# Two-layer mixer trunk with a 32-expert routed feed-forward stage

A Trainium2 kernel in raw Bass, and a series of changes to it. Each change is traced through the code, then its result is given.

The kernel runs two layers, each a mixer followed by 32 routed experts, with one instruction stream per engine ordered only by semaphores. For each expert GpSimd builds `pick` and `share`, TensorE gathers rows and multiplies by weights streamed through a six-slot ring, ScalarE computes tanh and copies `shareT` and `yb` out of PSUM, and VectorE turns rows into `xe` and `hidT`. Each expert owns `UNITS` = 8 counts of the main semaphores: an expert with more than `TOK` = 32 rows runs seven extra passes in `Fori(0, MORE)`, and otherwise the `Else` branch adds `MORE` = 7 by `sem_inc`. Outside the experts, `Steps` counts VectorE instructions while they are traced, and `v.sync()` waits for `dve_step` to reach that count.

## The inputs

The reference program's inputs, by name, type and shape:

~~~text
x: float32 [1, 256, 1024]
p: float32 [2, 1, 256, 256]
rel_bias: float32 [32, 8]
mix_norm_g: float32 [2, 1024]
ffn_norm_g: float32 [2, 1024]
ple_norm_g: float32 [2, 1024]
ev_w_in: float32 [1, 1024, 3144]
ev_conv_w: float32 [1, 4, 512]
ev_conv_b: float32 [1, 512]
ev_lru_wa: float32 [1, 8, 64, 64]
ev_lru_ba: float32 [1, 512]
ev_lru_wx: float32 [1, 8, 64, 64]
ev_lru_bx: float32 [1, 512]
ev_lru_lambda: float32 [1, 512]
ev_q_norm_g: float32 [1, 64]
ev_k_norm_g: float32 [1, 64]
ev_w_out: float32 [1, 1024, 1024]
od_w_in: float32 [1, 1024, 6144]
od_gn_g: float32 [1, 2048]
od_w_out: float32 [1, 2048, 1024]
moe_w_group: float32 [2, 1024, 4]
moe_w_expert: float32 [2, 1024, 32]
moe_w_gate: float32 [2, 32, 1024, 512]
moe_w_up: float32 [2, 32, 1024, 512]
moe_w_down: float32 [2, 32, 512, 1024]
ple_w_up: float32 [2, 256, 1024]
ple_w_gate: float32 [2, 1024, 1024]
~~~

## The kernel

This version passes the check below. Parts that the changes do not touch are left out, as marked.

~~~python
from contextlib import ExitStack
import concourse.bass as bass
from concourse import mybir
ALU = mybir.AluOpType
ACT = mybir.ActivationFunctionType
F32 = mybir.dt.float32
I32 = mybir.dt.int32
AX = mybir.AxisListType.X
ds = bass.ds
P = 128
D = 1024
KD = D // P
S = 256
NT = S // P
BLK = 512
SLOT = KD * BLK
NSLOT = 6
NH = 8
HD = 64
CH = 64
TOPK = 64
NE = 32
NG = 4
EPG = NE // NG
FF = 512
KF = FF // P
PAIRS = 2 * S
TOK = 32
MORE = S // TOK - 1
UNITS = MORE + 1
QUARTERS = 4
QD = D // QUARTERS
VD = 256
EPS = 1e-6
GN_EPS = 1e-5
GELU_C = 0.7978845608028654
BANKS = 8
VECS = 82
KEPT = 4 * P + PAIRS + 2 * NE + EPG + NH + VECS
REL0 = S - 1
MASK = -1.0e30
TAKEN = -3.0e38
OUTSIDE = -1.0e38
# ... lines 44 to 53 left out
    def expert_blocks(self, l):
        self.moe.append(len(self.order) + 1)
        self.order += [f"up{l}"] + ["expert"] * (3 * NE)
    def number(self, name):
        return self.order.index(name)
ROTATED = ("rq0", "rq1", "rk0", "rk1")
GATE_LAG, BACK_LAG = 2, 4
HEAD_STEPS = NH + BACK_LAG
# ... lines 62 to 108 left out
def trunk(nc, x, ple_norm_g, ev_w_in, ev_w_out, od_w_in, od_w_out, moe_w_gate, moe_w_up, moe_w_down, ple_w_up,
          ple_w_gate, l_kept, l_bias, l_index, l_lru, l_route, l_p, c_rope, c_decay, out):
    loads = Loads()
    JOBS = pe_jobs()
    assert len(set(JOBS)) == len(JOBS)
    BANK, TURN = banks_of(JOBS)
    bias_scratch = nc.dram_tensor("bias_scratch", (NH, BLK), F32).ap()
    bias_copies = nc.dram_tensor("bias_copies", (P, NH * BLK), F32).ap()
    with ExitStack() as ctx:
        def sb(name, shape, dt=F32):
            return ctx.enter_context(nc.sbuf_tensor(name, shape, dt))
        def sem(name):
            return ctx.enter_context(nc.semaphore(name))
# ... lines 122 to 129 left out
        ident, before, ones, headmean = (cmain[:, i * P:(i + 1) * P] for i in range(4))
        iota = cmain[:, 4 * P:4 * P + PAIRS]
        small = kept[:, 4 * P + PAIRS:KEPT - VECS]
        after32, ident32 = small[0:NE, 0:NE], small[0:NE, NE:2 * NE]
# ... lines 134 to 145 left out
        counts = sb("counts", [P, NE], I32)
        rk = sb("rk", [P, 2, NT, NE])
        wgt = sb("wgt", [P, 2, NT])
        lg = sb("lg", [P, NT, NG + NE])
# ... lines 150 to 154 left out
        ps = ctx.enter_context(nc.psum_tensor("ps", [P, BANKS, 512], F32))
        def view(off, *dims, base=arena):
            n = 1
            for d in dims:
                n *= d
            assert base is not arena or off + n <= 18720, off + n
            v = base[:, off:off + n]
            names = "abcd"[:len(dims)]
            if len(dims) == 1:
                return v
            return v.rearrange(f"p ({' '.join(names)}) -> p {' '.join(names)}", **dict(zip(names, dims)))
        xT2 = xT[:, :, :].rearrange("p k s -> p (k s)")
        def slot(n, k, cols):
            return ring[:, n % NSLOT, :].rearrange("p (k n) -> p k n", k=k, n=cols) if k * cols == SLOT \
                else ring[:, n % NSLOT, 0:k * cols].rearrange("p (k n) -> p k n", k=k)
        R = 0
# ... lines 171 to 201 left out
        rota = view(0, 2, 2, 512, base=xn)
        ple, pleg = view(0, NT, D), view(2048, D)
        squares = view(3072, 4, 512)
        sig, sigp = view(5120, 2, 512), view(6144, 2, 512)
        o = 7168
        th = view(o, 2, P); o += 256
        hid = view(o, P // KF, KF); o += 128
        hidT = view(o, KF, TOK); o += 128
        xturn = view(o, KD, TOK); o += 256
        xe = view(o, KD, TOK); o += 256
        xmore = view(o, KD, TOK); o += 256
        pick = view(o, NT, TOK); o += 64
        apart = view(o, NT, TOK); o += 64
        pick_more = view(o, NT, TOK); o += 64
        share = view(o, NT, TOK); o += 64
        share_more = view(o, NT, TOK); o += 64
        shareT = view(o, S); o += 256
        yb = view(o, QD); o += 256
        gT = view(o, KD, TOK); o += 256
        dgain = view(18720 - KD * P, KD, P)
        landed = [sem(f"landed{i}") for i in range(NSLOT)]
        bank_full = [sem(f"bank_full{i}") for i in range(BANKS)]
        bank_free = [sem(f"bank_free{i}") for i in range(BANKS)]
        h_loaded = [sem(f"h_loaded{t}") for t in range(NT)]
        const_loaded, table_loaded, pT_loaded = sem("const_loaded"), sem("table_loaded"), sem("pT_loaded")
        bias_stored, bias_copied, bias_loaded = sem("bias_stored"), sem("bias_copied"), sem("bias_loaded")
        ikw_loaded = sem("ikw_loaded")
        odd_loaded, route_loaded = sem("odd_loaded"), sem("route_loaded")
        pleg_loaded = sem("pleg_loaded")
        lruw_loaded = sem("lruw_loaded")
        stored = sem("stored")
        dve_step, act_step = sem("dve_step"), sem("act_step")
        sumsq_ready = sem("sumsq_ready")
        ms_ready = sem("ms_ready")
        rstd_ready = sem("rstd_ready")
        ple_ms_ready, ple_rstd_ready = sem("ple_ms_ready"), sem("ple_rstd_ready")
        xn_ready = sem("xn_ready")
        relu_ready, relu_used = sem("relu_ready"), sem("relu_used")
        mask_ready, bias_masked = sem("mask_ready"), sem("bias_masked")
        qms_ready, qstd_ready, qk_normed = sem("qms_ready"), sem("qstd_ready"), sem("qk_normed")
        bank_read = sem("bank_read")
        lamexp_ready, lamabs_ready = sem("lamexp_ready"), sem("lamabs_ready")
        pads_zero = sem("pads_zero")
        conv_ready = sem("conv_ready")
        z_ready, az_ready = sem("z_ready"), sem("az_ready")
        gelu_in, gelu_tanh = sem("gelu_in"), sem("gelu_tanh")
        usq_ready, uroot_ready = sem("usq_ready"), sem("uroot_ready")
        ya_ready = sem("ya_ready")
        max_ready, exp_ready, probs_ready = sem("max_ready"), sem("exp_ready"), sem("probs_ready")
        h_ready = sem("h_ready")
        rlog_ready, rexp_ready = sem("rlog_ready"), sem("rexp_ready")
        assign_ready = sem("assign_ready")
        info_ready, rk_ready, wgt_ready = sem("info_ready"), sem("rk_ready"), sem("wgt_ready")
        dgain_ready = sem("dgain_ready")
        apart_ready, pick_begun, pick_ready, share_ready = (sem("apart_ready"), sem("pick_begun"), sem("pick_ready"),
                                                            sem("share_ready"))
        picked_full, gu_full, share_full, y_full = (sem("picked_full"), sem("gu_full"), sem("share_full"), sem("y_full"))
        tanh_done, share_taken, y_taken = sem("tanh_done"), sem("share_taken"), sem("y_taken")
        xturn_done, xe_ready, gated_done, hid_done, hidT_ready = (sem("xturn_done"), sem("xe_ready"), sem("gated_done"),
                                                                  sem("hid_done"), sem("hidT_ready"))
        more_ready = sem("more_ready")
        sig_ready, sig_used = sem("sig_ready"), sem("sig_used")
        rot_parts, rot_ready = sem("rot_parts"), sem("rot_ready")
        inner_ready = sem("inner_ready")
        gn_ready, gn_root = sem("gn_ready"), sem("gn_root")
        gtanh_ready, gtanh_used, ret_y_ready = sem("gtanh_ready"), sem("gtanh_used"), sem("ret_y_ready")
        ro_ready = sem("ro_ready")
        def bank(name):
            return ps[:, BANK[name], :]
        def full(eng, name):
            eng.wait_ge(bank_full[BANK[name]], TURN[name])
        def emptied(name, ins):
            ins.then_inc(bank_free[BANK[name]], 1)
        def taken(eng, name):
            eng.wait_ge(bank_free[BANK[name]], TURN[name])
        def units(l, e):
            return UNITS * (NE * l + 1) + e * UNITS
        class Steps:
            def __init__(self, eng, sem):
                self.eng, self.sem, self.n = eng, sem, 0
            def __call__(self, ins):
                self.n += 1
                ins.then_inc(self.sem, 1)
            def sync(self):
                self.eng.wait_ge(self.sem, self.n)
        def bc(ap, axis, shape):
            return ap.unsqueeze(axis).to_broadcast(shape)
        even = ev_w_in[0].rearrange("(k p) n -> p k n", p=P)
        oddw = od_w_in[0].rearrange("(k p) n -> p k n", p=P)
        COL = {"xa": 0, "ga": 512, "q": 1024, "k": 1536, "v": 2048, "iq": 2560}
# ... lines 292 to 294 left out
        RELEASE = {"iq": "iq1", "q": "q1", "xa": "xa1", "k": "k1", "ga": "ga1", "v": "v1", "out0": "out_11",
# ... lines 296 to 299 left out
        for c in range(2):
            RELEASE[f"rq{c}"], RELEASE[f"rk{c}"] = f"rq{c}_1", f"rk{c}_1"
        block = ctx.enter_context(nc.Block())
        @block.sync
        def _(sync):
            def source(name):
# ... lines 306 to 315 left out
                if name.startswith("rout"):
                    k0 = 4 * int(name[4])
                    return slot(0, 4, D), od_w_out[0].rearrange("(k p) n -> p k n", p=P)[:, k0:k0 + 4, :]
                c0 = {"rq": 0, "rk": D, "rv": 2 * D, "rg": 4 * D}[name[:2]] + BLK * int(name[2])
                return slot(0, KD, BLK), oddw[:, :, c0:c0 + BLK]
            def slot_free(n):
# ... lines 322 to 331 left out
            def plain(n):
                slot_free(n)
                dst, src = source(loads.order[n])
                k, cols = dst.shape[1], dst.shape[2]
                sync.dma_start(slot(n, k, cols), src).then_inc(landed[n % NSLOT], 16)
            def expert(l, n, kind, e):
                w = (eg, eu, ed)[kind][l]
                dst = slot(n, KD, BLK) if kind < 2 else slot(n, KF, D)
                sync.dma_start(dst.unsqueeze(1), w[:, ds(e, 1), :, :]).then_inc(landed[n % NSLOT], 16)
            for t in range(NT):
                sync.dma_start(h[:, t, :], x[0, t * P:(t + 1) * P, :]).then_inc(h_loaded[t], 16)
# ... lines 343 to 380 left out
        def _(pe):
            next_job = [0]
            def begin(name):
                j = next_job[0]
                assert JOBS[j] == name, (JOBS[j], name)
                next_job[0] += 1
                if TURN[name] > 1:
                    pe.wait_ge(bank_free[BANK[name]], TURN[name] - 1)
                return bank(name)
            def end(name, ins):
                ins.then_inc(bank_full[BANK[name]], 1)
            def arrived(name):
                n = loads.number(name)
                pe.wait_ge(landed[n % NSLOT], 16 * (n // NSLOT + 1))
                return n
            def transposes(name, sources, base=0):
                b = begin(name)
                for i, src in enumerate(sources):
                    ins = nc.tensor.transpose(b[:, i * P:(i + 1) * P], src, ident)
                end(name, ins)
# ... lines 401 to 416 left out
            def rows(name, lhs, blocks, kper, tiles=range(NT)):
                part = held_rows(name, tiles, kper)
                for i, blk in enumerate(blocks):
                    part(lhs, blk, i * kper, kper * len(blocks))
# ... lines 421 to 436 left out
            def norm_transposes(name, count, src):
                for c in range(4):
                    if c == 0:
                        pe.wait_ge(*count)
                    transposes(f"{name}_{c}", [src[:, t, k * P:(k + 1) * P] for k in (2 * c, 2 * c + 1)
                                               for t in range(NT)])
# ... lines 443 to 473 left out
            def head_means(names, srcs):
                for i, (name, src) in enumerate(zip(names, srcs)):
                    b = begin(name)
                    taken(pe, src)
                    end(name, nc.tensor.matmul(b, headmean, sq[:, i, :], start=True, stop=True))
# ... lines 479 to 527 left out
            for s in (picked_full, gu_full, share_full, y_full):
                pe.sem_inc(s, UNITS)
            def moe(l):
                pe.wait_ge(pT_loaded, 16)
                def embed(t):
                    rows(f"up{l}", lambda k, t: pT[:, l, k, t * P:(t + 1) * P], [f"up{l}"], 2, (t,))
# ... lines 534 to 550 left out
                embed(1)
                none = bc(small[TOK:2 * TOK, 0:2 * NE], 1, [TOK, KD, 2 * NE])
                for q in (1, 2, 0, 3):
                    b = begin(f"acc{l}_{q}")
# ... lines 555 to 557 left out
                A = assign[:, 2].rearrange("p t g e -> p t (g e)")
# ... lines 559 to 564 left out
                def gather(which):
                    for t in range(NT):
                        for q in range(QUARTERS):
                            ins = nc.tensor.matmul(ps[TOK * q:TOK * q + TOK, 4, 0:QD], which[:, t, :],
                                                   xn_t[:, t, q * QD:(q + 1) * QD], start=t == 0, stop=t == NT - 1)
                    ins.then_inc(picked_full, 1)
                def gate_up(rows_, n):
                    w = [slot(m, KD, BLK).rearrange("p k (b h n) -> p k h b n", b=2, h=2) for m in (n, n + 1)]
                    for k in range(KD):
                        for i in range(4):
                            ins = nc.tensor.matmul(ps[TOK * i:TOK * i + TOK, 5, 0:2 * P].rearrange("p (b n) -> p b n", b=2),
                                                   rows_[:, k, :], w[i // 2][:, k, i % 2], start=k == 0, stop=k == KD - 1)
                    ins.then_inc(gu_full, 1)
                def turn_share(which):
                    for t in range(NT):
                        for q in range(QUARTERS):
                            ins = nc.tensor.matmul(ps[TOK * q:TOK * q + TOK, 6, t * P:(t + 1) * P], which[:, t, :], ident,
                                                   start=True, stop=True)
                    ins.then_inc(share_full, 1)
                def down(n):
                    wd = slot(n, KF, D)
                    for k in range(KF):
                        for q in range(QUARTERS):
                            ins = nc.tensor.matmul(ps[TOK * q:TOK * q + TOK, 7, 0:QD], hidT[:, k, :],
                                                   wd[:, k, q * QD:(q + 1) * QD], start=k == 0, stop=k == KF - 1)
                    ins.then_inc(y_full, 1)
                def combine(last):
                    for t in range(NT):
                        for q in range(QUARTERS):
                            ins = nc.tensor.matmul(ps[:, q, t * QD:(t + 1) * QD], shareT[TOK * q:TOK * q + TOK, t * P:(t + 1) * P],
                                                   yb[TOK * q:TOK * q + TOK, :], start=False, stop=last and t == NT - 1,
                                                   skip_group_check=True)
                            if last and t == NT - 1:
                                end(f"acc{l}_{q}", ins)
                def weights_landed(n, it):
                    pe.wait_ge(landed[n % NSLOT], 16 * (n // NSLOT + 1) + it * 16)
                def step(e, n, it, last=False):
                    u = units(l, e)
                    pe.wait_ge(xe_ready, u + 1)
                    for m in range(2):
                        weights_landed(n + m, it)
                    count = pe.value_load(counts[0:1, ds(e, 1)], min_val=0, max_val=S)
                    with pe.If(count > TOK):
                        with pe.Fori(0, MORE) as c:
                            pe.wait_ge(more_ready, MORE * NE * l + 1 + e * MORE + c)
                            gather(pick_more)
                            pe.wait_ge(xe_ready, u + 2 + c)
                            gate_up(xmore, n)
                            turn_share(share_more)
                            weights_landed(n + 2, it)
                            pe.wait_ge(hidT_ready, u + 1 + c)
                            down(n + 2)
                            pe.wait_ge(share_taken, u + 1 + c)
                            pe.wait_ge(y_taken, u + 1 + c)
                            combine(False)
                        pe.nop()
                    with pe.Else():
                        for s in (picked_full, gu_full, share_full, y_full):
                            pe.sem_inc(s, MORE)
                    gate_up(xe, n)
                    if not last:
                        pe.wait_ge(pick_ready, NE * l + 2 + e)
                        gather(pick)
                    pe.wait_ge(share_ready, NE * l + 1 + e)
                    turn_share(share)
                    weights_landed(n + 2, it)
                    pe.wait_ge(hidT_ready, u + UNITS)
                    down(n + 2)
                    pe.wait_ge(share_taken, u + UNITS)
                    pe.wait_ge(y_taken, u + UNITS)
                    combine(last)
                pe.wait_ge(info_ready, l + 1)
                pe.wait_ge(pick_ready, NE * l + 1)
                for name in (f"up{l}_11", f"count{l}", f"up{l}_01", f"up{l}_10"):
                    taken(pe, name)
                gather(pick)
                n0 = loads.moe[l]
                with pe.Fori(0, NE // 2 - 1) as it:
                    for u in range(2):
                        step(it * 2 + u, n0 + 3 * u, it)
                step(NE - 2, n0 + 3 * (NE - 2), 0)
                step(NE - 1, n0 + 3 * (NE - 1), 0, last=True)
# ... lines 647 to 654 left out
            def turn_rotated(i):
                for t in range(NT):
                    n = 2 * i + t
                    pe.wait_ge(rot_ready, n + 1)
                    transposes(f"{ROTATED[i]}T_{t}", [rotd[:, n % 2, j * P:(j + 1) * P] for j in range(4)])
# ... lines 660 to 702 left out
        def _(act):
            a = Steps(act, act_step)
            sc = nc.scalar
            def load(dst, src, s):
                act.dma_start(dst, src).then_inc(s, 16)
# ... lines 708 to 710 left out
            def norm(i, ready, tiles=range(NT)):
                for t in tiles:
                    act.wait_ge(*ready(t))
                    sc.activation(xn[:, t * D:(t + 1) * D], h[:, t, :], ACT.Square,
                                  accum_out=nrm[:, t:t + 1]).then_inc(sumsq_ready, 1)
            def copy_out(name, dst, src, scale=1.0):
                full(act, name)
                emptied(name, sc.activation(dst, src, ACT.Copy, scale=scale))
            def gained(name, g, c):
                full(act, name)
                for i in range(2):
                    ins = sc.activation(xT[:, 2 * c + i, :], bank(name)[:, i * S:(i + 1) * S], ACT.Identity,
                                        scale=g[:, 2 * c + i:2 * c + i + 1])
                emptied(name, ins)
# ... lines 725 to 740 left out
            def raw_and_square(name, which, i):
                full(act, name)
                a(sc.activation(qkT[:, which, 2 * i:2 * i + 2, :].rearrange("p m s -> p (m s)"), bank(name), ACT.Copy))
                emptied(name, sc.activation(sq[:, i, :], bank(name), ACT.Square))
# ... lines 745 to 755 left out
            def roots(first):
                for i in range(2):
                    act.wait_ge(qms_ready, first + i + 1)
                    sc.activation(rsq[:, i, :], rsq[:, i, :], ACT.Sqrt).then_inc(qstd_ready, 1)
# ... lines 760 to 799 left out
            for c in range(2):
                copy_out(f"pv{c}", ybT[:, 2 * c:2 * c + 2, :].rearrange("p m s -> p (m s)"), bank(f"pv{c}"))
            for s in (tanh_done, share_taken, y_taken):
                act.sem_inc(s, UNITS)
            def moe(l):
                norm(2 * l + 1, lambda t: (h_ready, NT * 3 * l + t + 1))
                for c in (1, 3):
                    gained(f"ffnT{l}_{c}", gffn[:, l, :], c)
                act.wait_ge(rlog_ready, 2 * l + 1)
                sc.activation(r8[:, 0, :, 0:NG], r8[:, 0, :, 0:NG], ACT.Exp).then_inc(rexp_ready, 1)
                for t in range(NT):
                    if t == 1:
                        act.wait_ge(rlog_ready, 2 * l + 2)
                        sc.activation(r1[:, 5, :], r1[:, 5, :], ACT.Exp).then_inc(rexp_ready, 1)
                    for half in range(2):
                        name = f"up{l}_{t}{half}"
                        full(act, name)
                        a(sc.activation(ple[:, t, half * 512:(half + 1) * 512], bank(name), ACT.Copy))
                        emptied(name, sc.activation(squares[:, 2 * t + half, :], bank(name), ACT.Square,
                                                    accum_out=nrm[:, 4 + 2 * t + half:5 + 2 * t + half]))
                act.wait_ge(info_ready, l + 1)
                def tanh(value):
                    act.wait_ge(gu_full, value)
                    sc.activation(th[0:2 * TOK].rearrange("p b n -> p (b n)"), ps[0:2 * TOK, 5, 0:2 * P], ACT.Tanh,
                                  scale=0.5).then_inc(tanh_done, 1)
                def take_share(value):
                    act.wait_ge(share_full, value)
                    sc.activation(shareT, ps[:, 6, 0:S], ACT.Copy).then_inc(share_taken, 1)
                def take_y(value):
                    act.wait_ge(y_full, value)
                    sc.activation(yb, ps[:, 7, 0:QD], ACT.Copy).then_inc(y_taken, 1)
                def step(e):
                    u = units(l, e)
                    count = act.value_load(counts[0:1, ds(e, 1)], min_val=0, max_val=S)
                    with act.If(count > TOK):
                        with act.Fori(0, MORE) as c:
                            tanh(u + 1 + c)
                            take_share(u + 1 + c)
                            take_y(u + 1 + c)
                        act.nop()
                    with act.Else():
                        for s in (tanh_done, share_taken, y_taken):
                            act.wait_ge(s, u)
                            act.sem_inc(s, MORE)
                    tanh(u + UNITS)
                    take_share(u + UNITS)
                    take_y(u + UNITS)
                with act.Fori(0, NE) as e:
                    step(e)
                for c in (1, 3):
                    copy_out(f"hT{l}_{c}", xT[:, 2 * c:2 * c + 2, :].rearrange("p m s -> p (m s)"), bank(f"hT{l}_{c}"))
                for n in range(4):
                    name = f"gate{l}_{n // 2}{n % 2}"
                    if n >= 2:
                        act.wait_ge(sig_used, 4 * l + n - 1)
                    full(act, name)
                    emptied(name, sc.activation(sig[:, n % 2, :], bank(name), ACT.Tanh, scale=0.5))
                    if n == 2 and l == 0:
                        norm(2, lambda t: (h_ready, NT * 2 + t + 1), (0,))
# ... lines 859 to 865 left out
            def turned_out(j):
                i, c = divmod(j, 2)
                for t in range(NT):
                    name = f"{ROTATED[j]}T_{t}"
                    copy_out(name, rkT[:, i, 4 * c:4 * c + 4, t * P:(t + 1) * P],
                             bank(name).rearrange("p (h s) -> p h s", h=4))
# ... lines 872 to 886 left out
        def _(dve):
            v = Steps(dve, dve_step)
            ve = nc.vector
            def normalise(i, t):
                dve.wait_ge(sumsq_ready, NT * i + t + 1)
                ve.tensor_scalar(nrm[:, 2 + t:3 + t], nrm[:, t:t + 1], 1.0 / D, EPS, ALU.mult,
                                 ALU.add).then_inc(ms_ready, 1)
                dve.wait_ge(rstd_ready, NT * i + t + 1)
                ve.tensor_scalar(xn[:, t * D:(t + 1) * D], h[:, t, :], nrm[:, 2 + t:3 + t], None,
                                 ALU.mult).then_inc(xn_ready, 1)
            def gained(name, g, c):
                full(dve, name)
                for i in range(2):
                    ins = ve.tensor_scalar(xT[:, 2 * c + i, :], bank(name)[:, i * S:(i + 1) * S],
                                           g[:, 2 * c + i:2 * c + i + 1], None, ALU.mult)
                    if i == 0:
                        v(ins)
                emptied(name, ins)
            def add_rows(name, norm=None):
                for t in range(NT):
                    for half in range(2):
# ... lines 908 to 911 left out
                        taken(dve, job)
                    dve.sem_inc(h_ready, 1)
                    if t == 0 and norm is not None:
                        normalise(norm, 0)
            for s in (xturn_done, xe_ready, gated_done, hid_done, hidT_ready):
                dve.sem_inc(s, UNITS)
            dve.wait_ge(const_loaded, 16)
            ve.scalar_tensor_tensor(out=sp[:, 0, :], in0=lam, scalar=-1.0, in1=lam, op0=ALU.mult, op1=ALU.max).then_inc(lamabs_ready, 1)
            v(ve.tensor_scalar(sp[:, 6, :], lam, -1.0, 0.0, ALU.mult, ALU.max))
            v(ve.tensor_scalar(lrub[:, :, :], vecs[:, 68:76].rearrange("p (g m) -> p g m", g=2), 0.5, None, ALU.mult))
            normalise(0, 0)
            normalise(0, 1)
# ... lines 924 to 1044 left out
            for t in range(NT):
# ... lines 1046 to 1059 left out
                v.sync()
                ve.tensor_scalar(soft[:, 0, t, :], soft[:, 0, t, :], -1.0, None, ALU.mult).then_inc(max_ready, 1)
            for t in range(NT):
                keys = (t + 1) * P
# ... lines 1064 to 1068 left out
            def gain_diagonals(l):
                ve.tensor_tensor(dgain, bc(ident, 1, [P, KD, P]), bc(gffn[:, l, :], 2, [P, KD, P]),
                                 ALU.mult).then_inc(dgain_ready, 1)
# ... lines 1072 to 1083 left out
            def moe(l):
# ... lines 1085 to 1095 left out
                v.sync()
                ve.tensor_tensor(r8[:, 0, :, 0:NG], grp, bc(r1[:, 0, :], 2, [P, NT, NG]),
                                 ALU.subtract).then_inc(rlog_ready, 1)
                first_of(grp, 1, 2, r1[:, 0, :], NG, r1[:, 1, :])
                oh = r8[:, 2, :, 0:NG]
                prod = rt[:, 0:NT * NE].rearrange("p (t g e) -> p t g e", t=NT, g=NG)
                for t in range(NT):
                    v(ve.tensor_tensor(prod[:, t], exp_l[:, t], bc(oh[:, t], 2, [P, NG, EPG]), ALU.mult))
                v.sync()
                within = r8[:, 3]
# ... lines 1106 to 1116 left out
                first_of(within, 1, 5, r1[:, 4, :], EPG, r1[:, 3, :])
                ve.tensor_tensor(r1[:, 5, :], r1[:, 4, :], r1[:, 2, :], ALU.subtract).then_inc(rlog_ready, 1)
                for i in range(2):
                    for t in range(NT):
                        v(ve.tensor_tensor(assign[:, i, t], bc(oh[:, t], 2, [P, NG, EPG]),
                                           bc(r8[:, 4 + i, t], 1, [P, NG, EPG]), ALU.mult))
                v.sync()
                A = [assign[:, i].rearrange("p t g e -> p t (g e)") for i in range(3)]
                ve.tensor_tensor(A[2], A[0], A[1], ALU.add).then_inc(assign_ready, 1)
                full(dve, f"count{l}")
                cb = bank(f"count{l}")
                ve.scalar_tensor_tensor(out=rk[:, 0].rearrange("p t e -> p (t e)"), in0=cb[:, 64:128], scalar=1.0,
                                        in1=assign[:, 2].rearrange("p t g e -> p (t g e)"), op0=ALU.add,
                                        op1=ALU.mult).then_inc(rk_ready, 1)
                emptied(f"count{l}", ve.tensor_copy(counts[0:1, :], cb[0:1, 0:NE]))
                taken(dve, f"count{l}")
                dve.sem_inc(info_ready, 1)
                dve.wait_ge(rexp_ready, 2 * l + 2)
                v(ve.tensor_reduce(r1[:, 6, :], r8[:, 0, :, 0:NG], AX, ALU.add))
                v(ve.tensor_scalar(r1[:, 7, :], r1[:, 5, :], 1.0, None, ALU.add))
                v.sync()
                v(ve.tensor_tensor(r1[:, 8, :], r1[:, 6, :], r1[:, 7, :], ALU.mult))
# ... lines 1139 to 1143 left out
                for t in range(NT):
                    v(ve.tensor_scalar(rk[:, 1, t, :], A[0][:, t, :], wgt[:, 0, t:t + 1], None, ALU.mult))
                v.sync()
                for t in range(NT):
                    ins = ve.scalar_tensor_tensor(out=rk[:, 1, t, :], in0=A[1][:, t, :], scalar=wgt[:, 1, t:t + 1],
                                                  in1=rk[:, 1, t, :], op0=ALU.mult, op1=ALU.add)
                    if t == 0:
                        v(ins)
                ins.then_inc(wgt_ready, 1)
                def turn_picked(dst, value):
                    dve.wait_ge(picked_full, value)
                    ve.transpose(xturn, ps[:, 4, 0:QD].rearrange("p (m k) -> p k m", k=KD)).then_inc(xturn_done, 1)
                    dve.wait_ge(xturn_done, value)
                    ve.tensor_tensor(dst, xturn, gT, ALU.mult).then_inc(xe_ready, 1)
                def hidden(value):
                    dve.wait_ge(tanh_done, value)
                    ve.scalar_tensor_tensor(out=th[0:2 * TOK].rearrange("p b n -> p (b n)"),
                                            in0=th[0:2 * TOK].rearrange("p b n -> p (b n)"), scalar=1.0,
                                            in1=ps[0:2 * TOK, 5, 0:2 * P], op0=ALU.add,
                                            op1=ALU.mult).then_inc(gated_done, 1)
                    dve.wait_ge(gated_done, value)
                    for b in range(2):
                        ins = ve.scalar_tensor_tensor(
                            out=hid[2 * TOK * b:2 * TOK * b + 2 * TOK].rearrange("p m k -> p (m k)"), in0=th[0:2 * TOK, b, :],
                            scalar=0.5, in1=ps[2 * TOK:P, 5, b * P:(b + 1) * P], op0=ALU.mult, op1=ALU.mult)
                    ins.then_inc(hid_done, 1)
                    dve.wait_ge(hid_done, value)
                    ve.transpose(hidT, hid.rearrange("p m k -> p k m")).then_inc(hidT_ready, 1)
                def more(e, c):
                    u = units(l, e)
                    dve.wait_ge(share_full, u + c)
                    for t in range(NT):
                        ve.tensor_scalar(pick_more[:, t], iota[:, ds(c * TOK + TOK + 1, TOK)], rk[:, 0, t, ds(e, 1)],
                                         None, ALU.is_equal)
                    for t in range(NT):
                        ins = ve.tensor_scalar(share_more[:, t], iota[:, ds(c * TOK + TOK + 1, TOK)],
                                               rk[:, 0, t, ds(e, 1)], rk[:, 1, t, ds(e, 1)], ALU.is_equal, ALU.mult)
                    ins.then_inc(more_ready, 1)
                    turn_picked(xmore, u + 2 + c)
                    hidden(u + 1 + c)
                def step(e, last=False):
                    u = units(l, e)
                    count = dve.value_load(counts[0:1, ds(e, 1)], min_val=0, max_val=S)
                    with dve.If(count > TOK):
                        with dve.Fori(0, MORE) as c:
                            more(e, c)
                        dve.nop()
                    with dve.Else():
                        dve.wait_ge(xe_ready, u + 1)
                        dve.wait_ge(hidT_ready, u)
                        for s in (xturn_done, xe_ready, gated_done, hid_done, hidT_ready, more_ready):
                            dve.sem_inc(s, MORE)
                    hidden(u + UNITS)
                    if not last:
                        turn_picked(xe, u + UNITS + 1)
                turn_picked(xe, units(l, 0) + 1)
                for name in (f"up{l}_01", f"up{l}_11"):
                    taken(dve, name)
                v(ve.tensor_reduce(nrm[:, 0:2], nrm[:, 4:8].rearrange("p (t n) -> p t n", t=NT), AX, ALU.add))
                v.sync()
                ve.tensor_scalar(nrm[:, 2:4], nrm[:, 0:2], 1.0 / D, EPS, ALU.mult, ALU.add).then_inc(ple_ms_ready, 1)
                dve.wait_ge(ple_rstd_ready, l + 1)
# ... lines 1206 to 1218 left out
                for q in range(QUARTERS):
                    dve.sem_inc(bank_free[BANK[f"acc{l}_{q}"]], 1)
                for c in (0, 2):
                    full(dve, f"hT{l}_{c}")
                    emptied(f"hT{l}_{c}", ve.tensor_copy(xT[:, 2 * c:2 * c + 2, :].rearrange("p m s -> p (m s)"),
                                                         bank(f"hT{l}_{c}")))
                for n in range(4):
# ... lines 1226 to 1235 left out
                    if half == 1:
                        v.sync()
                        dve.sem_inc(h_ready, 1)
            moe(0)
            normalise(2, 1)
            for c in (0, 2):
                gained(f"mixT1_{c}", gmix[:, 1, :], c)
            dve.wait_ge(odd_loaded, 32)
            for i, w in enumerate(("rq", "rk")):
                for c in range(2):
                    for t in range(NT):
# ... lines 1247 to 1254 left out
                        v(ve.tensor_tensor(rota[:, n % 2, 0, :].rearrange("p (h d) -> p h d", h=4),
                                           bank(name).rearrange("p (h d) -> p h d", h=4), bc(cs, 1, [P, 4, P]),
                                           ALU.mult))
                        v(ve.tensor_tensor(pb[:, :, 0, :], src[:, :, 1, :], bc(sn[:, 0:64], 1, [P, 4, 64]), ALU.mult))
                        emptied(name, ve.tensor_tensor(pb[:, :, 1, :], src[:, :, 0, :],
                                                       bc(sn[:, 64:128], 1, [P, 4, 64]), ALU.mult))
                        taken(dve, name)
                        dve.sem_inc(rot_parts, 1)
            def odd_back(c, t):
                name = f"yT{c}_{t}"
                full(dve, name)
                emptied(name, ve.tensor_tensor(yT[c][:, :, t * P:(t + 1) * P],
                                               bank(name).rearrange("p (k s) -> p k s", k=4),
                                               bc(ggn[:, 4 * c:4 * c + 4], 2, [P, 4, P]), ALU.mult))
            for hd in range(HEAD_STEPS):
                if hd < NH:
# ... lines 1271 to 1277 left out
                    taken(dve, name)
                    dve.sem_inc(inner_ready, 1)
                if 0 < hd <= NH:
                    g = hd - 1
# ... lines 1282 to 1292 left out
                    for t in range(NT):
                        ins = ve.tensor_scalar(ro[:, t, g * VD:(g + 1) * VD], bank(name)[:, t * VD:(t + 1) * VD],
                                               rt[:, 16 + 2 * t:17 + 2 * t], rt[:, 24 + t:25 + t], ALU.subtract,
                                               ALU.mult)
                        if t == 0:
# ... lines 1298 to 1300 left out
                if 0 <= n < NH:
# ... lines 1302 to 1306 left out
                    taken(dve, name)
                    dve.sem_inc(gtanh_used, 1)
                    for g in (2 * c, 2 * c + 1):
                        taken(dve, f"ro{g}")
                    cols = ro[:, t, c * 512:(c + 1) * 512]
                    ve.tensor_tensor(cols, cols, rota[:, n % 2, 1, :], ALU.mult).then_inc(ret_y_ready, 1)
                n = hd - BACK_LAG
                if 0 <= n < NH:
                    odd_back(n // 2, n % 2)
            gain_diagonals(1)
            add_rows("rout", 3)
            moe(1)
        @block.gpsimd
        def _(pool):
            po = nc.gpsimd
            for m in range(4):
                ins = po.memset(xa[:, m, 0:3], 0.0)
            ins.then_inc(pads_zero, 1)
            pool.wait_ge(const_loaded, 16)
            def root(i):
                for t in range(NT):
                    pool.wait_ge(ms_ready, NT * i + t + 1)
                    po.tensor_tensor(nrm[:, 2 + t:3 + t], nrm[:, 2 + t:3 + t], neghalf[:, 0:1],
                                     ALU.pow).then_inc(rstd_ready, 1)
            root(0)
            for t in range(NT):
                keys = (t + 1) * P
                pool.wait_ge(bias_loaded, 32)
                pool.wait_ge(mask_ready, t + 1)
                po.tensor_tensor(bias[t], bias[t], bc(score[:, t, 0:keys], 1, [P, NH, keys]),
                                 ALU.add).then_inc(bias_masked, 1)
            def moe(l):
                root(2 * l + 1)
                pool.wait_ge(h_ready, NT * (3 * l + 1))
                pool.dma_start(pleg, ple_norm_g[l:l + 1, :].to_broadcast([P, D])).then_inc(pleg_loaded, 16)
                def pick_rows(e):
                    po.tensor_tensor(apart, bc(iota[:, 1:1 + TOK], 1, [P, NT, TOK]),
                                     rk[:, 0, :, ds(e, 1)].to_broadcast([P, NT, TOK]),
                                     ALU.subtract).then_inc(apart_ready, 1)
                    pool.wait_ge(apart_ready, NE * l + 1 + e)
                    pool.sem_inc(pick_begun, 1)
                    po.tensor_scalar(pick, apart, 0.0, None, ALU.is_equal).then_inc(pick_ready, 1)
                def shares(e):
                    pool.wait_ge(share_full, units(l, e))
                    pool.wait_ge(pick_ready, NE * l + 1 + e)
                    po.tensor_tensor(share, pick, rk[:, 1, :, ds(e, 1)].to_broadcast([P, NT, TOK]),
                                     ALU.mult).then_inc(share_ready, 1)
                pool.wait_ge(rk_ready, l + 1)
                pick_rows(0)
                pool.wait_ge(ple_ms_ready, l + 1)
                po.tensor_tensor(nrm[:, 2:4], nrm[:, 2:4], neghalf[:, 0:2], ALU.pow).then_inc(ple_rstd_ready, 1)
                pool.wait_ge(wgt_ready, l + 1)
                with pool.Fori(0, NE - 1) as e:
                    shares(e)
                    pool.wait_ge(picked_full, units(l, e) + 1)
                    pool.wait_ge(share_ready, NE * l + 1 + e)
                    pick_rows(e + 1)
                shares(NE - 1)
            moe(0)
            root(2)
            for n in range(8):
                pool.wait_ge(rot_parts, n + 1)
                if n >= 2:
                    t = n % 2
                    full(pool, f"{ROTATED[(n - 2) // 2]}T_{t}")
                po.tensor_tensor(rotd[:, n % 2, :], rota[:, n % 2, 0, :], rota[:, n % 2, 1, :],
                                 ALU.add).then_inc(rot_ready, 1)
            for hd in range(NH):
                pool.wait_ge(gn_ready, hd + 1)
                po.tensor_tensor(rt[:, 24:26], rt[:, 24:26], neghalf[:, 0:2], ALU.pow).then_inc(gn_root, 1)
            moe(1)
_INS = ["x", "ple_norm_g", "ev_w_in", "ev_w_out", "od_w_in", "od_w_out", "moe_w_gate", "moe_w_up", "moe_w_down",
        "ple_w_up", "ple_w_gate"]
def _constants():
# ... lines 1381 to 1402 left out
    inv = f(10000.0) ** (-np.arange(half, dtype=f) / f(half))
    ang = np.arange(S, dtype=f)[:, None] * inv[None, :]
    cos, sin = np.cos(ang), np.sin(ang)
    rope = np.stack([np.concatenate([cos, cos], 1), np.concatenate([-sin, sin], 1)], 1)
    c_rope = np.ascontiguousarray(rope.reshape(NT, P, 2, P).transpose(1, 0, 2, 3)).astype(f)
    log_g = np.log(f(1.0) - f(2.0) ** (f(-5.0) - np.arange(NH, dtype=f)))
    diff = (np.arange(S, dtype=f)[None, :] - np.arange(P, dtype=f)[:, None])
    dec = np.where(diff[:, None, :] >= 0, np.exp(np.maximum(diff, 0)[:, None, :] * log_g[None, :, None]), 0.0)
    c_decay = (dec * P ** -0.5).astype(f)
    return {"c_main": c_main, "c_small": c_small, "c_onehot": c_onehot, "c_rope": c_rope, "c_decay": c_decay}
# ... lines 1413 to 1434 left out
def kernel(**inputs):
# ... lines 1436 to 1439 left out
    for name, a in _laid_out(inputs).items():
        arrays[f"in_{name}_dram"] = a
        args.append(nc.dram_tensor(f"in_{name}_dram", a.shape, mybir.dt.from_np(a.dtype), kind="ExternalInput").ap())
    args.append(nc.dram_tensor("out_dram", (1, S, D), F32, kind="ExternalOutput").ap())
# ... lines 1444 to 1447 left out
~~~

## The check

Each version is built for the chip and then run in the instruction-level simulator with its race detector on. The run must end, and the outputs must be finite and agree with the reference within bounds. A version can fail by a data race (a PSUM bank conflict among them), a semaphore race, a deadlock, NaN or inf, wrong values, a read of memory that it has not written, or a refusal by the build. The simulator fills memory that was never written with NaN and refuses most reads of bytes that still belong to an earlier tile.

## Change 1, to the kernel above

~~~diff
--- before.py
+++ after.py
@@ -839,7 +839,6 @@
                         act.nop()
                     with act.Else():
                         for s in (tanh_done, share_taken, y_taken):
-                            act.wait_ge(s, u)
                             act.sem_inc(s, MORE)
                     tanh(u + UNITS)
                     take_share(u + UNITS)
~~~

The change drops the wait for `u` on `tanh_done`, `share_taken` and `y_taken` before ScalarE adds `MORE` to each in the `Else` branch. Two things are to be checked: whether `y_taken` can reach `u` only after the previous expert's `take_y` has written `yb`, and whether `share_taken` can reach `u` only after the previous expert's `take_share` has written `shareT`.

`y_taken` starts at `UNITS` = 8; expert 0 takes it to 15 in `Else` and to 16 when the activation in `take_y` has written `yb`. TensorE waits for 16 before `combine`. Expert 1 has `u` = 16, and its `Else` now goes from `value_load` straight to `act.sem_inc(s, MORE)`. The Trainium skill's page "PSUM — Partial Sum Buffer" says a sequencer instruction waits only for dispatch of earlier engine instructions, so 15 + 7 = 22 can meet the wait with `yb` unwritten.

`share_taken` makes the same steps: 8, 15, then 16 from the activation into `shareT`. TensorE reaches `pe.wait_ge(share_taken, u + UNITS)` only after issuing `down(n + 2)`, whose `y_full` lets ScalarE move on. Its wait for 16 is open to that activation's +1 and to expert 1's +7, and nothing puts the +7 behind either.

`share_taken` precedes `y_taken` in the tuple, so it is met first; `tanh_done` was already consumed by `hidden` before `down`. `combine` can read a stale `shareT`.

Verdict: it fails with a semaphore race.

Result: the version failed with a semaphore race.

~~~text
SemaphoreRace: Activation (I-3313) increments semaphore 183:share_taken from 16 to 23 and is not ordered after PE (I-967)'s wait for it >= 16, which can be met by Activation (I-3323) (incremented it to 16) and also by this update: on hardware the wait may pass after either.
~~~

## Change 2, to the kernel above

~~~diff
--- before.py
+++ after.py
@@ -1189,8 +1189,6 @@
                             more(e, c)
                         dve.nop()
                     with dve.Else():
-                        dve.wait_ge(xe_ready, u + 1)
-                        dve.wait_ge(hidT_ready, u)
                         for s in (xturn_done, xe_ready, gated_done, hid_done, hidT_ready, more_ready):
                             dve.sem_inc(s, MORE)
                     hidden(u + UNITS)
~~~

The change drops the waits on `xe_ready` and `hidT_ready` before VectorE adds `MORE` to its semaphores in the `Else` branch. Two things are to be checked: whether `xe_ready` can reach `u + 1` only after `turn_picked` has finished writing `xe`, and whether `hidT_ready` can reach `u` only after the previous expert's transpose has finished writing `hidT`.

`xe_ready` starts at 8, and the first `turn_picked(xe, units(l, 0) + 1)` makes it 9. Expert 0 adds 7 in `Else`, giving 16, and its closing `turn_picked(xe, u + UNITS + 1)` gives 17 when the multiplication by `gT` has written `xe`. TensorE enters expert 1 with `pe.wait_ge(xe_ready, u + 1)`, which is 17. On VectorE no wait now separates that multiplication from expert 1's `dve.sem_inc(s, MORE)`. A `sem_inc` is a sequencer instruction and does not wait for the multiplication to finish, so 16 + 7 = 23 can meet the 17 first. The wait has two possible sources, and `gate_up(xe, n)` can read expert 0's rows.

`hidT_ready` reaches 16 when expert 0's transpose has written `hidT`. Behind it in VectorE's strict FIFO queue stands the transpose into `xturn`, and `dve.wait_ge(xturn_done, value)` for 17 follows that. This wait has passed before expert 1's branch, so `hidT_ready` keeps its meaning. The fault is at `xe_ready`.

Verdict: it fails with a semaphore race.

Result: the version failed with a semaphore race.

~~~text
SemaphoreRace: PE (I-982) waits for semaphore $186 xe_ready >= 17, which can be met by DVE (I-4039) (incremented it to 17) and also by DVE (I-4017) (incremented it to 24): on hardware the wait may pass after either.
~~~

## Change 3, to the kernel above

~~~diff
--- before.py
+++ after.py
@@ -211,7 +211,6 @@
         xe = view(o, KD, TOK); o += 256
         xmore = view(o, KD, TOK); o += 256
         pick = view(o, NT, TOK); o += 64
-        apart = view(o, NT, TOK); o += 64
         pick_more = view(o, NT, TOK); o += 64
         share = view(o, NT, TOK); o += 64
         share_more = view(o, NT, TOK); o += 64
@@ -230,7 +229,7 @@
         pleg_loaded = sem("pleg_loaded")
         lruw_loaded = sem("lruw_loaded")
         stored = sem("stored")
-        dve_step, act_step = sem("dve_step"), sem("act_step")
+        dve_step, act_step, pool_step = sem("dve_step"), sem("act_step"), sem("pool_step")
         sumsq_ready = sem("sumsq_ready")
         ms_ready = sem("ms_ready")
         rstd_ready = sem("rstd_ready")
@@ -253,8 +252,7 @@
         assign_ready = sem("assign_ready")
         info_ready, rk_ready, wgt_ready = sem("info_ready"), sem("rk_ready"), sem("wgt_ready")
         dgain_ready = sem("dgain_ready")
-        apart_ready, pick_begun, pick_ready, share_ready = (sem("apart_ready"), sem("pick_begun"), sem("pick_ready"),
-                                                            sem("share_ready"))
+        pick_ready, share_ready = sem("pick_ready"), sem("share_ready")
         picked_full, gu_full, share_full, y_full = (sem("picked_full"), sem("gu_full"), sem("share_full"), sem("y_full"))
         tanh_done, share_taken, y_taken = sem("tanh_done"), sem("share_taken"), sem("y_taken")
         xturn_done, xe_ready, gated_done, hid_done, hidT_ready = (sem("xturn_done"), sem("xe_ready"), sem("gated_done"),
@@ -605,13 +603,13 @@
                         weights_landed(n + m, it)
                     count = pe.value_load(counts[0:1, ds(e, 1)], min_val=0, max_val=S)
                     with pe.If(count > TOK):
+                        weights_landed(n + 2, it)
                         with pe.Fori(0, MORE) as c:
                             pe.wait_ge(more_ready, MORE * NE * l + 1 + e * MORE + c)
                             gather(pick_more)
                             pe.wait_ge(xe_ready, u + 2 + c)
                             gate_up(xmore, n)
                             turn_share(share_more)
-                            weights_landed(n + 2, it)
                             pe.wait_ge(hidT_ready, u + 1 + c)
                             down(n + 2)
                             pe.wait_ge(share_taken, u + 1 + c)
@@ -831,6 +829,9 @@
                 def step(e):
                     u = units(l, e)
                     count = act.value_load(counts[0:1, ds(e, 1)], min_val=0, max_val=S)
+                    act.wait_ge(tanh_done, u)
+                    act.wait_ge(share_taken, u)
+                    act.wait_ge(y_taken, u)
                     with act.If(count > TOK):
                         with act.Fori(0, MORE) as c:
                             tanh(u + 1 + c)
@@ -1184,13 +1185,13 @@
                 def step(e, last=False):
                     u = units(l, e)
                     count = dve.value_load(counts[0:1, ds(e, 1)], min_val=0, max_val=S)
+                    dve.wait_ge(xe_ready, u + 1)
+                    dve.wait_ge(hidT_ready, u)
                     with dve.If(count > TOK):
                         with dve.Fori(0, MORE) as c:
                             more(e, c)
                         dve.nop()
                     with dve.Else():
-                        dve.wait_ge(xe_ready, u + 1)
-                        dve.wait_ge(hidT_ready, u)
                         for s in (xturn_done, xe_ready, gated_done, hid_done, hidT_ready, more_ready):
                             dve.sem_inc(s, MORE)
                     hidden(u + UNITS)
@@ -1318,6 +1319,7 @@
             moe(1)
         @block.gpsimd
         def _(pool):
+            g = Steps(pool, pool_step)
             po = nc.gpsimd
             for m in range(4):
                 ins = po.memset(xa[:, m, 0:3], 0.0)
@@ -1340,17 +1342,15 @@
                 pool.wait_ge(h_ready, NT * (3 * l + 1))
                 pool.dma_start(pleg, ple_norm_g[l:l + 1, :].to_broadcast([P, D])).then_inc(pleg_loaded, 16)
                 def pick_rows(e):
-                    po.tensor_tensor(apart, bc(iota[:, 1:1 + TOK], 1, [P, NT, TOK]),
-                                     rk[:, 0, :, ds(e, 1)].to_broadcast([P, NT, TOK]),
-                                     ALU.subtract).then_inc(apart_ready, 1)
-                    pool.wait_ge(apart_ready, NE * l + 1 + e)
-                    pool.sem_inc(pick_begun, 1)
-                    po.tensor_scalar(pick, apart, 0.0, None, ALU.is_equal).then_inc(pick_ready, 1)
+                    for t in range(NT):
+                        ins = po.tensor_scalar(pick[:, t], iota[:, 1:1 + TOK], rk[:, 0, t, ds(e, 1)], None, ALU.is_equal)
+                    ins.then_inc(pick_ready, 1)
                 def shares(e):
                     pool.wait_ge(share_full, units(l, e))
-                    pool.wait_ge(pick_ready, NE * l + 1 + e)
-                    po.tensor_tensor(share, pick, rk[:, 1, :, ds(e, 1)].to_broadcast([P, NT, TOK]),
-                                     ALU.mult).then_inc(share_ready, 1)
+                    for t in range(NT):
+                        ins = po.tensor_scalar(share[:, t], iota[:, 1:1 + TOK], rk[:, 0, t, ds(e, 1)],
+                                               rk[:, 1, t, ds(e, 1)], ALU.is_equal, ALU.mult)
+                    ins.then_inc(share_ready, 1)
                 pool.wait_ge(rk_ready, l + 1)
                 pick_rows(0)
                 pool.wait_ge(ple_ms_ready, l + 1)
~~~

The change removes `apart`, computes `pick` and `share` per `t` directly from `iota` and `rk`, and moves or adds waits in the three `step` functions ahead of a branch or loop. Two things are to be checked: whether `pick_ready` and `share_ready`, raised only by the last `t`, cover both halves of `pick` and `share`, and whether every moved or added wait is reachable where it now stands.

`pick_rows` now issues two instructions, `t` = 0 and `t` = 1, and only the second carries `pick_ready`; `shares` does likewise with `share_ready`. The Trainium skill's page "GPSIMD Engine Reference" says core k serves its own 16 partitions, starts the next instruction after finishing its share of the current one, and that an instruction completes when all eight cores are done. Completion of `t` = 1 therefore covers `t` = 0. `share` no longer reads `pick`, and `rk_ready` and `wgt_ready` cover both scalars. `share_full` at `units(l, e)` and `picked_full` at `units(l, e) + 1` still protect the old contents from being overwritten.

Expert 0 has `u` = 8: ScalarE's three semaphores start at 8, `hidT_ready` at 8, and `turn_picked` has made `xe_ready` 9. Each expert before the last then adds 7 by either branch and 1 afterwards, so expert 1 finds 16, 16, 16, 16 and 17, all from instructions its own engine issued earlier. On TensorE, load `n + 2` reuses the slot of load `n - 4`, used before this step, so its early wait needs nothing from the loop.

Verdict: it passes the check.

Result: the version passed the check.
